# A change to a kernel

A Trainium2 kernel in raw Bass. Each change is traced through the code before it is run; then its result is given, and at the end why.

## The inputs

From the reference program:

~~~python
D_MODEL = 1024
BATCH = 1
SEQ = 512
DEPTH = 2
DEC_BATCH = 8
DEC_SEQ = 8
PAST_LEN = 256
PAGE_SIZE = 128
D_MIX = D_MODEL
D_A = D_MIX // 2
H_A = 8
DH_A = D_A // H_A
CHUNK = 128
D_B = D_MIX - D_A
H_B = 4
DV = D_B // H_B
DK = DV // 2
D_QK = H_B * 2 * DK
D_IN = 2 * D_A + 2 * D_QK + D_B
Q_BLOCK = 128
ATTN_SCALE = DK ** -0.5
NEG_INF = -1e30
N_GROUPS = 4
E_PER = 4
N_EXP = N_GROUPS * E_PER
TOP_K = 2
D_E = 256
EPS = 1e-6
kernel_name = "hymba_chunkmlp_diffattn_hmoe_step"
_drawn_inputs = setup_inputs
def setup_inputs(seed: int = 0) -> dict:
    key = jax.random.key(seed)
    ks = jax.random.split(key, 26)
    n_pages = PAST_LEN // PAGE_SIZE
    n_used = DEC_BATCH * n_pages
    n_pool = n_used + n_used // 4
    f = jnp.float32
    nrm = lambda k, shape, s: jax.random.normal(k, shape, f) * s
    gain = lambda k, shape: 1.0 + 0.02 * jax.random.normal(k, shape, f)
    page_table = jax.random.permutation(ks[4], n_pool)[:n_used].reshape(DEC_BATCH, n_pages).astype(jnp.int32)
    return {
        "x_prompt": nrm(ks[0], (BATCH, SEQ, D_MODEL), 1.0),
        "x_sample": nrm(ks[1], (DEC_BATCH, DEC_SEQ, D_MODEL), 1.0),
        "cache_k": nrm(ks[2], (DEPTH, n_pool, PAGE_SIZE, H_B, 2 * DK), 1.0),
        "cache_v": nrm(ks[3], (DEPTH, n_pool, PAGE_SIZE, H_B, DV), 1.0),
        "page_table": page_table,
        "norm1_g": gain(ks[5], (DEPTH, D_MODEL)),
        "w_in": nrm(ks[6], (DEPTH, D_MODEL, D_IN), D_MODEL ** -0.5),
        "a_vnorm_g": gain(ks[7], (DEPTH, D_A)),
        "a_ws": nrm(ks[8], (DEPTH, H_A, CHUNK, CHUNK), CHUNK ** -0.5),
        "a_bs": 1.0 + nrm(ks[9], (DEPTH, H_A, CHUNK), 0.02),
        "qn_g": gain(ks[10], (DEPTH, DK)),
        "kn_g": gain(ks[11], (DEPTH, DK)),
        "lam_q1": nrm(ks[12], (DEPTH, DK), 0.1),
        "lam_k1": nrm(ks[13], (DEPTH, DK), 0.1),
        "lam_q2": nrm(ks[14], (DEPTH, DK), 0.1),
        "lam_k2": nrm(ks[15], (DEPTH, DK), 0.1),
        "b_onorm_g": gain(ks[16], (DEPTH, DV)),
        "w_out": nrm(ks[17], (DEPTH, D_MIX, D_MODEL), D_MIX ** -0.5),
        "norm2_g": gain(ks[18], (DEPTH, D_MODEL)),
        "router_g": nrm(ks[19], (DEPTH, D_MODEL, N_GROUPS), D_MODEL ** -0.5),
        "router_e": nrm(ks[20], (DEPTH, D_MODEL, N_EXP), D_MODEL ** -0.5),
        "w_gate": nrm(ks[21], (DEPTH, N_EXP, D_MODEL, D_E), D_MODEL ** -0.5),
        "w_up": nrm(ks[22], (DEPTH, N_EXP, D_MODEL, D_E), D_MODEL ** -0.5),
        "w_down": nrm(ks[23], (DEPTH, N_EXP, D_E, D_MODEL), D_E ** -0.5),
    }
def setup_inputs(seed=0):
    import zlib
    import numpy as np
    out = dict(_drawn_inputs(seed))
    spreads = {}
    factors = {'a_vnorm_g': 8.108, 'a_bs': 9.624, 'b_onorm_g': 2.966, 'norm2_g': 4.162}
    for name, (base, spread) in spreads.items():
        noise = np.random.default_rng([zlib.crc32(name.encode()), seed]).standard_normal(out[name].shape)
        drawn = base * np.exp(spread * noise) if base else spread * noise
        out[name] = __import__('jax').numpy.asarray(drawn.astype(out[name].dtype))
    for name, factor in factors.items():
        out[name] = (out[name] * factor).astype(out[name].dtype)
    return out
~~~

## The kernel

This version passes the check below. Parts that the changes do not touch are left out, as marked.

~~~python
import math
from contextlib import ExitStack, contextmanager
import numpy as np
import concourse.bass as bass
from concourse import mybir
ALU = mybir.AluOpType
ACT = mybir.ActivationFunctionType
AX = mybir.AxisListType
F32 = mybir.dt.float32
BF16 = mybir.dt.bfloat16
P = 128
L = 2
D = 1024
KD = D // P
NT = 5
TP = 4
TOK = NT * P
PLACE = (0, 1, 2, 4, 3)
# ... lines 19 to 21 left out
NROW = NB * NS
# ... lines 23 to 45 left out
EXTRA = 12
# ... lines 47 to 61 left out
C_ROWS = slice(8 * P + 64, 8 * P + 64 + NT * 4)
# ... lines 63 to 74 left out
SLOTS = [[(0, 0, 128)], [(1, 0, 128)], [(2, 0, 128)], [(8, 0, 64), (9, 0, 64)], [(3, 0, 128)], [(10, 0, 64), (11, 0, 64)],
         [(4, 0, 96), (3, P, 32)], [(5, 0, 96), (7, 0, 32)], [(6, 0, 96), (7, 32, 32)], [(14, 0, 64), (15, 0, 64)], [(12, 0, 128)],
         [(SPILL, 0, 32), (13, 0, 96)]]
NSLOT = len(SLOTS)
# ... lines 79 to 82 left out
class Count:
# ... lines 84 to 86 left out
    def __init__(self, sem, name, totals, start=0, answers=None):
        self.sem, self.name, self.totals = sem, name, totals
        self.local, self.where = start, totals.setdefault(("where", name), {})
# ... lines 90 to 95 left out
    def inc(self, *label, by=1):
        self.local += by
        self.where[(Count.layer, *label)] = (self.local, tuple(n for n, _, _ in Count.loops))
        return self.sem, by
    def value(self, local, names):
        active = {n: i for n, i, _ in Count.loops}
        out = local
# ... lines 103 to 106 left out
    def at(self, *label, less=0):
        local, names = (self.answers or self).where.get((Count.layer, *label), (1 + less, ()))
        return self.sem, self.value(local - less + (self.begin if self.answers else 0), names)
    def now(self, more=0):
        return self.value(self.local + more, [n for n, _, _ in Count.loops])
TURNS = {"extra": EXTRA // 2 - 1}
def layers():
    for l in range(L):
        Count.layer = l
        yield l
def only_if(eng, cond, body, arrivals=(), uncounted=(), otherwise=None):
    before = {c: c.local for c in Count.every}
    with eng.If(cond):
        body()
    after = {c: c.local for c in Count.every}
    with eng.Else():
        for c in before:
            c.local = before[c]
        if not arrivals:
            eng.drain()
        if otherwise:
            otherwise()
        for c in before:
            if after[c] != c.local and c not in uncounted:
                if c in arrivals:
                    eng.wait_ge(c.sem, c.now())
                eng.sem_inc(c.sem, after[c] - c.local)
                c.local = after[c]
# ... lines 135 to 140 stand in the diff
        only_if(eng, some, body, arrivals=arrivals, uncounted=uncounted, otherwise=otherwise)
        totals[key] = {c.name: c.local - before[c] for c in before}
# ... lines 143 to 149 stand in the diff
            finish()
            more = {c: c.local - before[c] for c in before}
        if otherwise:
            otherwise()
        for c in before:
            end = before[c] + totals[key][c.name] + more[c]
# ... lines 156 to 165 stand in the diff
    ends = {c: c.local for c in Count.every}
    with eng.Else():
        for c in before:
            c.local = before[c]
        body()
        finish()
    for c in before:
        c.local = ends[c]
    eng.nop()
def extras(eng, name, n_extra, slot, done=None, otherwise=None, start=None, finish=lambda: None, carry=None, early=False, **moved):
    def pair(key, number, q):
        slot(key, 0, number, q)
        only_if(eng, n_extra > number + 1, lambda: slot(key, 1, number + 1, q), **moved)
    def others():
        with turns(eng, "extra") as q:
            only_if(eng, n_extra > q * 2 + 2, lambda: pair("x", q * 2 + 2, q), **moved)
    def first():
        if start:
            start()
        pair("e", 0, 0)
        only_if(eng, n_extra > 2, others, **moved)
        if done:
            done()
    unless(eng, name, n_extra < 1, n_extra > 0, first, finish, otherwise=otherwise, carry=carry, first=early, **moved)
@contextmanager
def turns(eng, name):
    before = {c: c.local for c in Count.every}
    with eng.Fori(0, TURNS[name]) as i:
# ... lines 194 to 196 left out
    for c in Count.every:
        if c in before and c.local != before[c]:
            c.totals[(c.name, name)] = c.local - before[c]
            c.local = before[c] + TURNS[name] * (c.local - before[c])
def program(nc, totals, d):
    Count.loops, Count.every, Count.layer = [], [], 0
    with ExitStack() as ctx:
        def sb(name, shape, dt=F32):
            return ctx.enter_context(nc.sbuf_tensor(name, shape, dt))
        def count(name, start=0, answers=None):
            return Count(ctx.enter_context(nc.semaphore(name)), name, totals, start, answers)
        h_rows = nc.dram_tensor("h_rows", [TOK, D], F32).ap()
        y_rows = nc.dram_tensor("y_rows", [2 * TOK, D], F32).ap()
# ... lines 210 to 231 left out
        g1_sb = sb("g1_sb", [P, L, KD])
# ... lines 233 to 252 left out
        y_low, y_high = (cols[:, :].rearrange("p (t n) -> p t n", t=NT) for cols in (qk, cat_cols))
# ... lines 254 to 283 left out
        stat = {}
        used = 0
        for name, w in [("ss", NT), ("rs", NT), ("ssk", 8 * NT), ("rsk", 8 * NT), ("ssa", NT), ("rsa", NT),
                        ("sso", 4 * NT), ("rso", 4 * NT), ("mx", 8), ("nb", 8), ("sm", 16), ("co", 8), ("r0", 8),
                        ("mxs", 4), ("nbs", 4), ("sms", 4), ("lam", 4), ("gm", 5), ("gs", 5), ("gw", 5),
                        ("rank", 100), ("goh", 20), ("em", 20), ("es", 20), ("ex", 80), ("ms", 8), ("rowf", 1), ("gAB", 10), ("cnt", 16), ("nov", 16), ("ovb", 16), ("vt", 5), ("size", 16), ("at", 16), ("cap", 16), ("late", 5), ("tab", 1), ("spill", 16), ("inl", 2), ("gE", 1), ("gX", 1), ("rowl", 2)]:
            stat[name] = st[:, used:used + w]
            used += w
        assert used <= 640
        ident, identb = c32[:, C_ID], c16[:, B_ID]
        FIRST = {"S0": 0, "J": 1, "T0": 2, "T1": 3, "S1": 4, "I": 5, "O": 6, "F": 7}
        full = {u: count(f"full_{u}") for u in FIRST}
        read = {u: count(f"read_{u}", 1, full[u]) for u in FIRST}
        def bank(u, k=0):
            return ps[:, FIRST[u] + k, :]
        landed = [count(f"landed_{s}") for s in range(BUFFERS)]
        piece_used = count("piece_used", CREDIT)
        x_in = [count(f"x_in{t}") for t in range(NT)]
        c32_in, c16_in = count("c32_in"), count("c16_in")
        par_in, ws_in, g1_in = count("par_in"), count("ws_in"), count("g1_in")
        kc_in, vc_in = ([count(f"{n}_in{b}") for b in range(2)] for n in ("kc", "vc"))
        kc_used, vc_used = count("kc_used", 2), count("vc_used", 2)
        pages_in = count("pages_in")
        k_stored, va_stored, v_stored, stored = count("k_stored"), count("va_stored"), count("v_stored"), count("stored")
        act_s, dve_s, pool_s = count("act_s"), count("dve_s"), count("pool_s")
        dve_c, pool_c = count("dve_c"), count("pool_c")
        pool_passed = ctx.enter_context(nc.semaphore("pool_passed"))
        x_ready = count("x_ready", NT)
        h_stored, h_last = count("h_stored"), count("h_last")
        hs_in = [count(f"hs_in{b}") for b in range(2)]
        hs_used = [count(f"hs_used{b}", 1) for b in range(2)]
        y_out = [count(f"y_out{b}") for b in range(2)]
# ... lines 316 to 321 stand in the diff
        passed = {e: ctx.enter_context(nc.semaphore(f"passed_{e}")) for e in ("sp", "act", "dve", "pe")}
        block = ctx.enter_context(nc.Block())
        GROUPS = [range(0, 1), range(1, 2), range(2, 3), range(3, 7), range(7, 11), range(11, NSLOT)]
        MAIN_GROUPS = len(GROUPS)
        GROUPS += [range(E + 4 * i, E + 4 * i + 4) for i in range(EXTRA // 4)]
        EXTRA_AT = {"e": W_LAYER, "x": W_LAYER + 2 * PER_EXPERT}
        INDEX_IN = ["I" if g < MAIN_GROUPS else "T0" for g in range(len(GROUPS))]
        INDEX_AT = {1: 3, 3: 4, 5: 5}
        PLACES_AT = {1: 3, 3: 4, 5: 5}
        BY_PRODUCTS = (NSLOT - 2, NSLOT - 1)
        LAST = [n for n, parts in enumerate(SLOTS) if parts[0][0] >= E - G][0]
# ... lines 333 to 339 stand in the diff
            return [(slice(P - sum(w for _, _, w in SLOTS[n][i:]), P - sum(w for _, _, w in SLOTS[n][i + 1:])), pos, first)
                    for i, (pos, first, _) in enumerate(SLOTS[n])]
        def columns(n):
            out, w = [], math.gcd(*(w for _, _, w in SLOTS[n]))
            for at, pos, _ in shares(n):
                begin = at.start
                while begin < at.stop:
                    out.append((slice(begin, begin + w), pos))
                    begin += w
            return out
        def weighed(n):
            return [pos for part, _, _ in SLOTS[n] for pos in (SPILL_FOR if part == SPILL else (part,))]
        USES = []
        for n in range(NSLOT + 1):
            if n < NSLOT:
                USES += [((pos, hf), (n, hf)) for hf in range(2) for pos in weighed(n)]
            if n >= 1:
                USES += [((pos, 2), (n - 1, 2)) for pos in weighed(n - 1)]
        LOADS = list(dict.fromkeys(part for part, _ in USES))
        assert len(LOADS) == W_LAYER - N_DENSE
        PIECE_AT = {part: N_DENSE + j for j, part in enumerate(LOADS)}
        LAST_USE = {part: where for part, where in USES}
        PASSED = list(dict.fromkeys(where for _, where in USES))
        FREED = {where: [part for part in LOADS if LAST_USE[part] == where] for where in PASSED}
        GONE = [part for where in PASSED for part in FREED[where]]
        STEADY, EXTRA_BUFFERS = (6, 4, 7, 5, 0, 2, 8, 3, 1, 9), (2, 3, 6, 7, 8, 9)
        FIRST_OTHER = [j for j, c in enumerate(STEADY) if c >= RING][0]
# ... lines 367 to 383 left out
        SMALL = {3: [("ss", 0)], 4: [("usT", 0)], 5: [("pT", 0)], 6: [("so", 0)], 7: [("ss", 1)], 9: [("pT", 1), ("mix", 0)], 10: [("so", 1)],
                 11: [("ss", 2)], 13: [("pT", 2), ("mix", 1)], 14: [("so", 2), ("mix", 2)], 15: [("ss", 3)],
                 16: [("mix", 3)], 17: [("pT", 3), ("wsS", 0)], 18: [("so", 3), ("mix", 4)]}
        FOLD_AT = {n - 1: g for n, works in SMALL.items() for name, g in works if name == "pT"}
        STEPS = TP * H + 3
        SAMPLE_IN = {"kv": "J", "qva": "S0"}
        SAMPLE_OUT = "J"
        SAMPLE_GATES = ((LOW, slice(0, W // 2)), (HIGH, slice(W // 2, W)))
        HEADS_IN = ("T0", "T1", "O", "T0", "T1")
        def spare_turn(n):
            return f"T{(n + 1) % 2}"
        OT = {0: "T1", 1: "T1", 2: "T0", TP - 1: "T1", TP: "T0"}
        MIX_IN = {t: "F" for t in range(NT)}
        MIX_IN[TP - 1] = spare_turn([n for n, works in SMALL.items() if ("mix", TP - 1) in works][0])
        SO_AT = {g: spare_turn(n) for n, works in SMALL.items() for name, g in works if name == "so"}
        PT_STEPS = [n for n, works in SMALL.items() for name, _ in works if name == "pT"]
        PT_AT = {g: spare_turn(n) for n, works in SMALL.items() for name, g in works if name == "pT"}
        def extra_slots(eng, name):
            eng.wait_ge(*dve_s.at("flags"))
            eng.sem_inc(passed[name], 1)
            return eng.value_load(flags[0:1, 0:1], min_val=0, max_val=EXTRA)
        @block.sync
        def _(sp):
            for c in [*read.values(), piece_used, kc_used, vc_used, x_ready, *hs_used]:
                sp.sem_inc(c.sem, c.begin)
            def x_load(t):
                n = NROW if t == TP else P
# ... lines 411 to 418 stand in the diff
                for i in range(W_LAYER):
                    if l * PER_LAYER + freed_before(i) + CREDIT > 0:
                        sp.wait_ge(piece_used.sem, l * PER_LAYER + (freed_before(i) + CREDIT))
                    if i == 2 and l == 0:
                        for t in range(1, NT):
                            x_load(t)
                        sp.dma_start(c32[:, P:NC32], d["c32"][:, P:NC32]).then_inc(*c32_in.inc(by=16))
# ... lines 426 to 432 stand in the diff
                        sp.wait_ge(*full["O"].at("o", TP - 1))
                        sp.wait_ge(*full[SO_AT[3]].at("so", 3))
                    if i == N_DENSE + FIRST_OTHER:
                        sp.wait_ge(*k_stored.at("k"))
                        sp.wait_ge(*v_stored.at("v"))
                    if i == N_DENSE + 3:
                        sp.wait_ge(*hs_in[0].at("hs", "m", 0))
                    if i == N_DENSE + 4:
                        sp.wait_ge(*h_last.at("h"))
                    if i == N_DENSE + 6:
                        sp.wait_ge(*hs_in[1].at("hs", "m", 1))
                    at = l * W_ROWS + i
                    if i >= N_DENSE:
                        pos, part = LOADS[i - N_DENSE]
                        if pos not in expert_at:
                            if not expert_at:
                                sp.wait_ge(*dve_s.at("order"))
                            expert_at[pos] = sp.value_load(order[0:1, pos:pos + 1], min_val=0, max_val=E - 1)
                        at = expert_at[pos] * PER_EXPERT + (l * W_ROWS + N_DENSE + part)
                    sp.dma_start(piece(i), d["w"][bass.DynSlice(at, 1), :, :].rearrange("a p n -> (a p) n")
                                 ).then_inc(*landed[SLOT[i]].inc("w", i, by=16))
                if l + 1 < L:
                    for b in range(2):
                        sp.wait_ge(*y_out[b].at("y", "m", last_slot(b, BY_PRODUCTS[0])))
                    sp.dma_start(y_high[:, 0, :], y_rows[0:P, :]).then_inc(*ahead_in.inc("ahead", by=16))
                    low = slice(TOK + PLACE[1] * P, TOK + PLACE[1] * P + P)
                    sp.dma_start(y_low[:, 1, :], y_rows[low, :]).then_inc(*early_in[1].inc("early", by=16))
                n_extra = extra_slots(sp, "sp")
                def load(key, b, number, q):
                    e = sp.value_load(flags[0:1, bass.DynSlice(number + 1, 1)] if key == "x" else flags[0:1, number + 1:number + 2], min_val=0, max_val=E - 1)
                    for j in range(PER_EXPERT):
                        i = EXTRA_AT[key] + b * PER_EXPERT + j
                        sp.wait_ge(piece_used.sem, l * PER_LAYER + q * (2 * PER_EXPERT) + (max(i - RING + 1, W_LAYER) + CREDIT))
                        sp.dma_start(piece(i),
                                     d["w"][bass.DynSlice(l * W_ROWS + e * PER_EXPERT + (N_DENSE + j), 1), :, :].rearrange("a p n -> (a p) n")
                                     ).then_inc(*landed[SLOT[i]].inc("w", i, by=16))
                extras(sp, "sp", n_extra, load, arrivals=landed)
            other_high()
            for t in range(NT):
                n = NROW if t == TP else P
                sp.wait_ge(x_ready.sem, L * NT + t + 1)
                sp.dma_start(d["ys"] if t == TP else d["yp"][t * P:(t + 1) * P, :], x[0:n, t, :]).then_inc(*stored.inc(by=16))
            sp.wait_ge(stored.sem, stored.now())
            sp.wait_ge(*v_stored.at("v"))
            sp.wait_ge(*va_stored.at("va"))
            sp.wait_ge(*k_stored.at("k"))
        @block.gpsimd
        def _(pool):
            nc.gpsimd.memset(half[:, :], -0.5).then_inc(*pool_c.inc("half"))
            pool.dma_start(pages[:, :], d["pages"]).then_inc(*pages_in.inc(by=16))
            def wait(sem, value):
                pool.wait_ge(sem, value)
                pool.sem_inc(pool_passed, 1)
# ... lines 486 to 499 left out
            for l in layers():
# ... lines 501 to 512 left out
                if l == 0:
                    wait(*dve_s.at("blank"))
                    for at in (0, *(TOK + t * P for t in range(NT))):
                        pool.dma_start(y_rows[at:at + P, :], blank).then_inc(*blank_out.inc(by=16))
# ... lines 517 to 583 left out
                def scatter(b, index, key, landed):
                    for u in ("J", "I") if key == ("m", NSLOT - 1) else ("O",):
                        wait(*read[u].at("down", *key))
                    rows = y_rows[0:TOK, :] if key[0] == "m" and key[1] >= LAST else y_rows
                    pool.indirect_dma_start(rows, bass.IndirectOffsetOnAxis(index, 0), y_sb[:, b, :], None,
                                            bounds_check=rows.shape[0] - 1, oob_is_err=False).then_inc(*landed.inc("y", *key, by=16))
                wait(*h_last.at("h"))
                def gather_main(m):
                    wait(*dve_s.at("rows", min(g for g, es in enumerate(GROUPS) if m in es)))
# ... lines 593 to 595 left out
                for n in range(NSLOT):
                    if n + 3 < NSLOT:
                        gather_main(n + 3)
                    if n == NSLOT - 2:
                        wait(*dve_s.at("flags"))
                        n_extra = pool.value_load(flags[0:1, 0:1], min_val=0, max_val=EXTRA)
                    if n == BY_PRODUCTS[0] and l + 1 < L:
                        wait(*ahead_in.at("ahead"))
                    scatter(n % 2, isca[:, n:n + 1], ("m", n), y_out[n % 2])
                def move(key, b, number, q):
# ... lines 606 to 618 left out
                    only_if(pool, n_extra > number + 2, next_in, uncounted=hs_inx)
                def first_extra(b):
                    gather(b, igat[:, E + b:E + b + 1], ("x0", b), hs_inx[b])
                def first_extras():
                    wait(*dve_s.at("idx", len(GROUPS) - 1))
                    first_extra(0)
                    only_if(pool, n_extra > 1, lambda: first_extra(1), uncounted=hs_inx)
                extras(pool, "pool", n_extra, move, start=first_extras, uncounted=[*hs_inx, *y_outx])
        ATT = [(i, h) for i in range(TP) for h in range(H)]
        @block.tensor
        def _(pe):
# ... lines 630 to 647 left out
            def turn_half(stage, t, hf):
                rows = x[:, t, :]
                u = f"T{hf}"
                claim(u)
                for j in range(HALF):
                    k = hf * HALF + j
                    mm(bank(u)[:, j * P:(j + 1) * P], rows[:, k * P:(k + 1) * P], ident, tr=True,
# ... lines 655 to 665 left out
            for l in layers():
                def turn_input(t, l):
# ... lines 668 to 670 left out
                    elif t == 0:
                        pe.wait_ge(x_half.sem, l)
                        turn_rows("h1", 0, (x_ready.sem, l * NT + 1))
                        return
                    turn_rows("h1", t, (x_ready.sem, l * NT + (t + 1)))
# ... lines 676 to 683 left out
                def rows(name, c, l, tiles=range(TP)):
# ... lines 685 to 704 left out
                def sample_rows(name, low, high):
# ... lines 706 to 710 left out
                    for k in range(KD):
                        for rows_at, c in ((LOW, low), (HIGH, high)):
                            if name == "qva" and c == high and k % HALF == 0:
                                arrived(2 * c + k // HALF)
                            mm(bank(u)[rows_at, :], hT[:, k, TP * P:TP * P + NROW], ring[:, SLOT[2 * c + k // HALF], (k % HALF) * W:(k % HALF + 1) * W],
                               start=(k == 0), stop=(k == KD - 1), inc=full[u].inc("z", name) if (k == KD - 1 and c == high) else None)
                    for c in (low, high) if name == "kv" else (low,):
# ... lines 718 to 728 left out
                rows("k", 0, l, range(1 if l else 0, TP))
# ... lines 730 to 733 left out
                rows("v", 1, l)
                sample_rows("kv", 0, 1)
                rows("q", 2, l)
# ... lines 737 to 1019 left out
                def index_rows(g):
# ... lines 1021 to 1023 left out
                    for n, s in enumerate(GROUPS[g]):
                        for t in range(NT):
                            ends = n == len(GROUPS[g]) - 1 and t == NT - 1
                            if s >= E:
                                mm(bank(u)[:, n * 4:n * 4 + 4], onehot[:, s % 4, t, :], rows_ofx[:, s - E, t, :],
                                   start=(t == 0), stop=(t == NT - 1), inc=full[u].inc("idx", g) if ends else None)
                                continue
                            for at, pos in columns(s):
                                mm(bank(u)[at, n * 4:n * 4 + 4], onehot[:, s % 4, t, at], rows_of[:, t, pos, :],
                                   start=(t == 0), stop=(t == NT - 1), inc=full[u].inc("idx", g) if ends and at.stop == P else None)
# ... lines 1034 to 1063 left out
                def down(b, key, parts, between=None):
                    out = ("J", "I") if key == ("m", NSLOT - 1) else ("O",)
# ... lines 1066 to 1081 left out
                    for _ in range(number):
                        pending.append((piece_used, ()))
                def flush():
                    claim("T0")
                    while pending:
                        mm(bank("T0")[:, 0:P], ident, ident, tr=True)
                def second_index(j):
                    if j == 1:
                        index_rows(1)
                for n in range(NSLOT + 1):
                    b = n % 2
                    if n == NSLOT - 2:
                        pe.wait_ge(*dve_s.at("spill"))
                        spill_in += [pe.value_load(order[0:1, E + part:E + part + 1], min_val=0, max_val=RING - 1) for part in range(PER_EXPERT)]
                    if n < NSLOT:
                        up(b, ("m", n), 0, weights(n, 0), None if n else second_index)
                        free(len(FREED[n, 0]))
                    if n == 0:
                        index_rows(2)
                    if 1 <= n < NSLOT:
                        turn_act(1 - b, ("m", n - 1))
                    if n < NSLOT:
                        up(b, ("m", n), 1, weights(n, 1))
                        free(len(FREED[n, 1]))
                    if n == 0:
                        index_rows(0)
                    if n in INDEX_AT:
# ... lines 1109 to 1114 stand in the diff
                        down(1 - b, ("m", n - 1), weights(n - 1, 2), last_turn if n == NSLOT - 1 else None)
                        free(len(FREED[n - 1, 2]))
                for hf in range(2 if l + 1 < L else 0):
                    claim(f"S{hf}")
                    for i, n in enumerate(BY_PRODUCTS):
                        pe.wait_ge(*dve_s.at("by", i))
                        pe.wait_ge(*read[("J", "I")[hf] if i else "O"].at("down", "m", n))
# ... lines 1122 to 1128 stand in the diff
                        rows("k", 0, l + 1, (0,))
                        Count.layer = l
                def slot(key, b, number, q):
                    i = EXTRA_AT[key] + b * PER_EXPERT
                    pe.reg_add(gathered[b], gathered[b], 16)
                    turn_in(b, (key, b), (hs_inx[b].sem, pe.snap(gathered[b])))
                    for hf in range(2):
                        up(b, (key, b), hf, [(slice(0, P), i + hf)])
                        free(1)
                    turn_act(b, (key, b))
                    down(b, (key, b), [(slice(0, P), i + 2)])
                    free(1)
                    flush()
                def extra_index():
                    for g in range(MAIN_GROUPS, len(GROUPS)):
                        index_rows(g)
                def carried(sem, by):
                    pe.matmul(bank("I")[0:P, 0:P], ident, ident).then_inc(sem, by)
                claim("I")
                extras(pe, "pe", n_extra, slot, start=extra_index, finish=next_tile, carry=carried)
        @block.scalar
        def _(act):
            def store_rows(t, scaled=False):
                if not scaled:
                    act.wait_ge(*dve_s.at("hn2", t))
                arrival = h_last.inc("h", by=16) if scaled else h_stored.inc("h", t, by=16)
                act.dma_start(h_rows[PLACE[t] * P:(PLACE[t] + 1) * P, :], hn2[:, t, :]).then_inc(*arrival)
# ... lines 1156 to 1162 left out
            for l in layers():
# ... lines 1164 to 1168 left out
                def square_first(t):
                    act.wait_ge(x_in[t].sem, 16)
                    act.wait_ge(x_ready.sem, l * NT + (t + 1))
# ... lines 1172 to 1316 left out
                def result(b, key, reused):
                    ends = key == ("m", NSLOT - 1)
                    act.wait_ge(*full["J" if ends else "O"].at("down", *key))
                    if reused:
                        act.wait_ge(*y_out[b].at("y", "m", last_slot(b) if key[0] in "ex" else key[1] - 2))
                    if ends:
# ... lines 1323 to 1327 left out
                def low_load(t, arrival):
                    rows = NROW if t == TP else P
                    act.dma_start(y_low[0:rows, t, :], y_rows[TOK + PLACE[t] * P:TOK + PLACE[t] * P + rows, :]).then_inc(*arrival)
                for n in range(NSLOT + 1):
                    if 1 <= n < NSLOT:
                        act_turned((n - 1) % 2, ("m", n - 1))
                    if n < NSLOT:
                        silu(n % 2, ("m", n))
                    if n == 2:
                        logits_exp()
                    if n == LAST + 1:
                        for b in range(2):
                            act.wait_ge(*y_out[b].at("y", "m", last_slot(b, LAST)))
                        for t in lows_early(l):
                            if l + 1 == L or t == 0:
                                low_load(t, early_in[t].inc("early", by=16))
                    if n == NSLOT - 1:
                        act_turned(n % 2, ("m", n))
                    if n >= 1:
                        result((n - 1) % 2, ("m", n - 1), n >= 3)
                n_extra = extra_slots(act, "act")
                def slot(key, b, number, q):
                    silu(b, (key, b))
                    act_turned(b, (key, b))
                    result(b, (key, b), True)
                    act.reg_add(scattered[b], scattered[b], 16)
                    act.wait_ge(y_outx[b].sem, act.snap(scattered[b]))
                    act.sem_inc(passed["act"], 1)
                def high_load(t):
                    n = NROW if t == TP else P
                    act.dma_start(y_high[0:n, t, :], y_rows[PLACE[t] * P:PLACE[t] * P + n, :]).then_inc(*high_in[t].inc("high", by=16))
                def scattered_mains():
# ... lines 1360 to 1366 stand in the diff
                        if t < NT:
                            if t in lows_early(l):
                                act.wait_ge(*dve_s.at("low", t))
# ... lines 1370 to 1383 stand in the diff
        def _(dve):
            vec = nc.vector
            def link(ins):
                ins.then_inc(*dve_c.inc())
                dve.wait_ge(dve_c.sem, dve_c.now())
            vec.memset(x[NROW:P, TP, :], 0.0)
            vec.memset(v[LOW, TP, :], 0.0)
            vec.memset(blank, 0.0).then_inc(*dve_s.inc("blank"))
            def constants():
                dve.wait_ge(c32_in.sem, 16)
                dve.wait_ge(c16_in.sem, 16)
                vec.tensor_copy(c16[:, :], cat_cols[:, 0:NC16]).then_inc(*dve_s.inc("init"))
                rows = c32[:, C_ROWS].rearrange("p (t c) -> p t c", c=4)
                vec.tensor_copy(rows_of[:, :, :, :], rows.unsqueeze(2).to_broadcast([P, NT, E + 1, 4]))
                vec.tensor_copy(rows_ofx[:, :, :, :], rows.unsqueeze(1).to_broadcast([P, EXTRA, NT, 4]))
            def norm_tile(stage, stage_r, gain):
                def scaled(t):
                    dve.wait_ge(*pool_c.at(stage_r, t))
                    vec.tensor_scalar(hn2[:, t, :] if stage == "h2" else hn[:, t % 2, :], x[:, t, :], stat["rs"][:, t:t + 1], None, ALU.mult).then_inc(*dve_s.inc("hn" + stage[1], t))
                def turned(t, halves=(0, 1)):
                    for hf in halves:
                        dve.wait_ge(*full[f"T{hf}"].at("x" if stage == "h2" else stage, t, hf))
                        g = gain[:, hf * HALF:(hf + 1) * HALF].unsqueeze(2).to_broadcast([P, HALF, P])
                        vec.tensor_tensor(hT[:, hf * HALF:(hf + 1) * HALF, t * P:(t + 1) * P],
                                          bank(f"T{hf}").rearrange("p (j t) -> p j t", j=HALF), g, ALU.mult).then_inc(*read[f"T{hf}"].inc("x" if stage == "h2" else stage, t, hf))
                return scaled, turned
            def groups(ap, n, w):
# ... lines 1411 to 1415 left out
            for l in layers():
# ... lines 1417 to 1780 left out
                def index(g):
# ... lines 1782 to 1787 left out
                    vec.tensor_scalar(igat[:, s0:s0 + n], work[:, 0:n], SKIP, None, ALU.add).then_inc(*dve_s.inc("rows", g))
                    for i, s in enumerate(BY_PRODUCTS if l + 1 < L else ()):
# ... lines 1790 to 1796 left out
                def main_group(g):
# ... lines 1798 to 1801 left out
                    for i, s in enumerate(BY_PRODUCTS if l + 1 < L else ()):
# ... lines 1803 to 1828 left out
                def gate_values():
# ... lines 1830 to 1843 left out
                    for a, sel in enumerate((selA, selB)):
                        link(vec.tensor_tensor(work, g80, sel, ALU.mult))
                        link(vec.tensor_reduce(stat["gAB"][:, a * NT:(a + 1) * NT], work.rearrange("p (t e) -> p t e", t=NT), AX.X, ALU.add))
                def late_gates():
                    late, lower = stat["late"], stat["gAB"][:, NT:2 * NT]
# ... lines 1849 to 1852 left out
                    if l + 1 == L:
                        return
                    here, past, gate = stat["gE"], stat["gX"], stat["gAB"][:, 0:1]
# ... lines 1856 to 1862 left out
                def spill_place(over, cap):
                    mine, before, sums, may = stat["spill"], stat["nov"], stat["vt"], stat["ovb"]
# ... lines 1865 to 1870 left out
                    link(vec.tensor_reduce(before, pairs, AX.X, ALU.add))
                    link(vec.scalar_tensor_tensor(mine, before, 0.5, mine, ALU.is_lt, ALU.mult))
                    link(vec.tensor_tensor(before, mine, may, ALU.mult))
                    link(vec.tensor_reduce(sums[:, 0:1], before, AX.X, ALU.add))
# ... lines 1875 to 1879 left out
                    link(vec.tensor_tensor(before, mine, cap, ALU.mult))
                    link(vec.tensor_reduce(sums[:, 1:2], before, AX.X, ALU.add))
# ... lines 1882 to 1887 left out
                def extra_plan():
# ... lines 1889 to 1903 left out
                    end = cmpB.rearrange("p n j -> p (n j)")[:, 0:EXTRA * E].rearrange("p (s e) -> p s e", s=EXTRA)
# ... lines 1905 to 1908 left out
                    link(vec.tensor_tensor(end, nov.unsqueeze(1).to_broadcast([P, EXTRA, E]), slots, ALU.is_gt))
                    link(vec.tensor_tensor(own, own, end, ALU.mult))
# ... lines 1911 to 1925 left out
                def add_rows(t, gate, rows, arrival):
                    n = NROW if t == TP else P
                    dve.wait_ge(*arrival)
                    return vec.scalar_tensor_tensor(x[0:n, t, :], rows[0:n, t, :], gate[0:n, :], x[0:n, t, :], ALU.mult, ALU.add)
                def add_low(t):
                    add_rows(t, stat["gAB"][:, NT + t:NT + t + 1], y_low, early_in[t].at("early")).then_inc(*dve_s.inc("low", t))
# ... lines 1932 to 1946 left out
                for n in range(NSLOT):
# ... lines 1948 to 1961 left out
                    if n + 1 < NSLOT:
# ... lines 1963 to 1967 left out
                for t in LOW_AT[NSLOT - 1]:
                    if t in lows_early(l):
                        add_low(t)
                n_extra = extra_slots(dve, "dve")
                if l + 1 < L:
                    add_rows(0, stat["gE"], y_high, ahead_in.at("ahead")).then_inc(*dve_s.inc("ahead"))
                    dve.wait_ge(*dve_s.at("ahead"))
                for hf in range(2 if l + 1 < L else 0):
                    dve.wait_ge(*full[f"S{hf}"].at("by", hf))
                    cols = x[:, 0, hf * W:(hf + 1) * W]
                    vec.scalar_tensor_tensor(cols, bank(f"S{hf}"), stat["gAB"][:, 0:1], cols, ALU.mult, ALU.add).then_inc(*read[f"S{hf}"].inc("by", hf))
                def first_ready():
                    if l + 1 == L:
                        return
                    dve.sem_inc(*x_half.inc())
                    dve.sem_inc(*x_ready.inc())
                def slot(key, b, number, q):
                    in_turned(b, (key, b))
                    gated(b, (key, b))
                def add_late():
                    if l + 1 < L:
                        for hf in range(2):
                            dve.wait_ge(*read[f"S{hf}"].at("by", hf))
                        link(add_rows(0, stat["gX"], y_high, high_in[0].at("high")))
                    for t in range(NT):
                        link(add_rows(t, stat["late"][:, t:t + 1], y_low, low_in[t].at("low") if t in lows_early(l) else early_in[t].at("early")))
                def extra_index():
                    for g in range(MAIN_GROUPS, len(GROUPS)):
                        extra_group(g)
# ... lines 1997 to 2003 stand in the diff
                        if l + 1 < L:
                            Count.layer = l + 1
                            turned(0)
                            Count.layer = l
                        else:
                            add_high(0)
# ... lines 2010 to 2016 stand in the diff
                            sums("k", 0)
                        if t >= 2:
                            turned(t - 1)
# ... lines 2020 to 2025 stand in the diff
def layout(a):
    f = np.float32
    def blocks(w):
        k, n = w.shape
        return w.reshape(k // (HALF * P), HALF, P, n // W, W).transpose(3, 0, 2, 1, 4).reshape(-1, P, PIECE)
    w_in, w_out = a["w_in"], a["w_out"]
    w = np.empty((L * W_ROWS, P, PIECE), f)
    for l in range(L):
        parts = w[l * W_ROWS:(l + 1) * W_ROWS]
        cols = blocks(w_in[l])
        for i, c in enumerate((3, 4, 2, 0, 1)):
            parts[2 * i:2 * i + 2] = cols[2 * c:2 * c + 2]
        parts[N_IN:N_DENSE] = blocks(w_out[l])
        for e in range(E):
            at = N_DENSE + PER_EXPERT * e
            parts[at:at + 2] = blocks(np.concatenate([a["w_gate"][l, e], a["w_up"][l, e]], axis=1))
            parts[at + 2] = a["w_down"][l, e].reshape(2, P, D).transpose(1, 0, 2).reshape(P, 2 * D)
    par = np.zeros((L, P, NPAR), f)
    def put(name, value):
        par[:, :, PAR[name]] = value
    put("g2", a["norm2_g"].reshape(L, KD, P).transpose(0, 2, 1))
    put("qn", np.concatenate([a["qn_g"], a["qn_g"]], axis=1)[:, :, None])
    put("on", a["b_onorm_g"][:, :, None])
    for l in range(L):
        init = 0.8 - 0.6 * math.exp(-0.3 * l)
        par[l, :, PAR["init"]] = init
# ... lines 2052 to 2055 left out
    bs = a["a_bs"].reshape(L, 4, 2, P).transpose(0, 2, 1, 3).reshape(L, 2, 4 * P)
    put("bs", np.repeat(bs, DHA, axis=1))
    router = np.concatenate([a["router_g"], a["router_e"]], axis=2)
    par[:, :, PAR["router"].start:PAR["router"].start + KD * 20] = router.reshape(L, KD, P, 20).transpose(0, 2, 1, 3).reshape(L, P, KD * 20)
# ... lines 2060 to 2083 left out
    rows = np.zeros((P, NT, 4))
    rows[:, :, 0], rows[:, :, 1], rows[:, :, 2] = r[:, None], P * np.array(PLACE)[None, :], -SKIP
    c32[:, C_ROWS] = rows.reshape(P, -1)
# ... lines 2087 to 2099 left out
        at = B_SAMPLE.start + g * P
# ... lines 2101 to 2104 left out
    return {
        "xp": a["x_prompt"].reshape(4 * P, D), "xs": a["x_sample"].reshape(NROW, D),
        "w": w, "par": par, "g1": a["norm1_g"].reshape(L, KD, P).transpose(2, 0, 1), "ws": a["a_ws"].transpose(0, 3, 1, 2),
        "ck": a["cache_k"].transpose(0, 1, 4, 3, 2).reshape(L * NPOOL, P, H, P),
        "cv": a["cache_v"].reshape(L * NPOOL, P, W),
# ... lines 2110 to 2116 left out
def kernel(**inputs):
# ... lines 2118 to 2126 left out
    return (o["yp"].reshape(1, 4 * P, D), o["ys"].reshape(NB, NS, D), o["kp"].reshape(L, 1, 4 * P, H, 2 * DK),
            o["vp"].reshape(L, 1, 4 * P, H, DV), o["ks"].reshape(L, NB, NS, H, 2 * DK), o["vs"].reshape(L, NB, NS, H, DV),
            o["cvs"].reshape(L, NB, NS, HA * DHA))
~~~

## The check

Each version is built for the chip and then run in the instruction-level simulator with its race detector on. The run must end, and the outputs must be finite and agree with the reference within bounds. A version can fail by a data race, a semaphore race, a deadlock, NaN or inf, wrong values, a read of memory that it has not written, or a refusal by the build. The simulator fills memory that was never written with NaN and refuses most reads of bytes that still belong to an earlier tile.

## Change 1, to the kernel above

~~~diff
--- before.py
+++ after.py
@@ -135,6 +135,21 @@
     eng.nop()
 def unless(eng, name, none, some, body, finish, arrivals=(), uncounted=(), otherwise=None, carry=None, first=False):
     before = {c: c.local for c in Count.every}
+    if carry:
+        with eng.If(some):
+            body()
+            ends = {c: c.local for c in before}
+            finish()
+        with eng.Else():
+            for c in before:
+                c.local = before[c]
+            for c in before:
+                if ends[c] != c.local and c not in uncounted:
+                    carry(c.sem, ends[c] - c.local)
+                    c.local = ends[c]
+            finish()
+        eng.nop()
+        return
     totals = Count.every[0].totals
     key = ("branch", name, Count.layer)
     if key not in totals:
@@ -143,7 +158,7 @@
         finish()
         return
     with eng.If(none):
-        if not arrivals and not carry:
+        if not arrivals:
             eng.drain()
         more = {c: 0 for c in before}
         if first:
@@ -156,10 +171,7 @@
             if end != c.local and c not in uncounted:
                 if c in arrivals:
                     eng.wait_ge(c.sem, c.now())
-                if carry:
-                    carry(c.sem, end - c.local)
-                else:
-                    eng.sem_inc(c.sem, end - c.local)
+                eng.sem_inc(c.sem, end - c.local)
                 c.local = end
         if not first:
             finish()
@@ -316,6 +328,7 @@
         hs_inx = [count(f"hs_inx{b}") for b in range(2)]
         y_outx = [count(f"y_outx{b}") for b in range(2)]
         rows_done = count("rows_done")
+        side_in = {t: count(f"side_in{t}") for t in (1, 3)}
         early_in, low_in, high_in = ([count(f"{n}_in{t}") for t in range(NT)] for n in ("early", "low", "high"))
         id_in, blank_out = count("id_in"), count("blank_out")
         x_half, ahead_in = count("x_half"), count("ahead_in")
@@ -333,7 +346,8 @@
         LOW_AT = {LAST + 1: (0, 1), LAST + 2: (2, 3, 4)}
         def lows_early(l):
             return range(2 if l + 1 < L else NT)
-        HIGH_BY_SP = (1, 3)
+        def high_by_sp(l):
+            return () if l + 1 < L else (1, 3)
         def last_slot(b, below=NSLOT):
             return max(n for n in range(below) if n % 2 == b)
         def shares(n):
@@ -411,8 +425,8 @@
                 sp.dma_start(x[0:n, t, :], d["xs"] if t == TP else d["xp"][t * P:(t + 1) * P, :]).then_inc(*x_in[t].inc(by=16))
             def other_high():
                 sp.wait_ge(*rows_done.at("rows"))
-                for t in HIGH_BY_SP:
-                    sp.dma_start(y_high[:, t, :], y_rows[PLACE[t] * P:PLACE[t] * P + P, :]).then_inc(*high_in[t].inc("high", by=16))
+                for t in high_by_sp(l):
+                    sp.dma_start(y_high[:, t, :], y_rows[PLACE[t] * P:PLACE[t] * P + P, :]).then_inc(*side_in[t].inc("high", by=16))
             x_load(0)
             for l in layers():
                 expert_at = {}
@@ -426,7 +440,6 @@
                         sp.dma_start(cat_cols[:, 0:NC16], d["c16"]).then_inc(*c16_in.inc(by=16))
                     elif i == 2:
                         Count.layer = l - 1
-                        other_high()
                         sp.wait_ge(*high_in[TP].at("high"))
                         Count.layer = l
                     if i == N_DENSE:
@@ -1109,6 +1122,8 @@
                         index_rows(INDEX_AT[n])
                     if n + 1 < NSLOT:
                         turn_in(1 - b, ("m", n + 1), hs_in[1 - b].at("hs", "m", n + 1))
+                    if n == NSLOT:
+                        n_extra = extra_slots(pe, "pe")
                     if n >= 1:
                         def last_turn():
                             turn_act(b, ("m", NSLOT - 1))
@@ -1122,7 +1137,6 @@
                         mm(bank(f"S{hf}"), late_hot[i], y_sb[:, n % 2, hf * W:(hf + 1) * W], start=(i == 0), stop=(i == 1),
                            inc=full[f"S{hf}"].inc("by", hf) if i else None)
                 flush()
-                n_extra = extra_slots(pe, "pe")
                 def next_tile():
                     if l + 1 < L:
                         Count.layer = l + 1
@@ -1360,7 +1374,8 @@
                     for b in range(2):
                         act.wait_ge(*y_out[b].at("y", "m", last_slot(b)))
                     act.wait_ge(*full["O"].at("down", "x", 1))
-                    act.sem_inc(*rows_done.inc("rows"))
+                    if l + 1 == L:
+                        act.sem_inc(*rows_done.inc("rows"))
                 def load_again():
                     scattered_mains()
                     for t in range(NT + 2):
@@ -1370,14 +1385,14 @@
                                 low_load(t, low_in[t].inc("low", by=16))
                             else:
                                 low_load(t, early_in[t].inc("early", by=16))
-                        if t >= 2 and t - 2 not in HIGH_BY_SP:
+                        if t >= 2 and t - 2 not in high_by_sp(l):
                             high_load(t - 2)
                 def load_high():
                     scattered_mains()
                     for t in range(int(l + 1 < L), NT):
                         if t not in lows_early(l):
                             low_load(t, early_in[t].inc("early", by=16))
-                        if t not in HIGH_BY_SP:
+                        if t not in high_by_sp(l):
                             high_load(t)
                 extras(act, "act", n_extra, slot, done=load_again, otherwise=load_high)
         @block.vector
@@ -1997,7 +2012,7 @@
                         index(g)
                 extras(dve, "dve", n_extra, slot, done=add_late, start=extra_index, finish=first_ready, early=True)
                 def add_high(t):
-                    add_rows(t, stat["gAB"][:, t:t + 1], y_high, high_in[t].at("high")).then_inc(*x_ready.inc())
+                    add_rows(t, stat["gAB"][:, t:t + 1], y_high, (side_in if t in high_by_sp(l) else high_in)[t].at("high")).then_inc(*x_ready.inc())
                 scaled, turned = norm_tile("h1", "rs1", g1_sb[:, min(l + 1, L - 1), :])
                 for t in range(NT + 1):
                     if t == 0:
@@ -2010,7 +2025,6 @@
                     elif t < NT:
                         if t not in lows_early(l):
                             add_low(t)
-                        add_high(t)
                     if l + 1 < L:
                         Count.layer = l + 1
                         if t == NT:
@@ -2020,6 +2034,8 @@
                         if t == NT:
                             sums("k", 1)
                         Count.layer = l
+                    if 0 < t < NT:
+                        add_high(t)
         return totals
 _SHAPES = [("yp", (4 * P, D)), ("ys", (NROW, D)), ("kp", (L, TP, P, W)), ("vp", (L, TP, P, W)), ("ks", (L, NROW, W)),
            ("vs", (L, NROW, W)), ("cvs", (L, NROW, W))]
~~~

### Trace

1. Hunks in order.
 - `unless`: new `carry` path, `If(some)` body and finish, `Else` carry and finish; old carry lines removed.
 - `side_in`: two new semaphores, tiles 1 and 3.
 - `HIGH_BY_SP` becomes `high_by_sp(l)`: empty in layer 0, (1, 3) in layer 1.
 - `other_high`: increments `side_in`; its call at `i == 2` of layer 1 is removed.
 - TensorE: `extra_slots(pe, "pe")` moves into the slot loop at `n == NSLOT`.
 - ScalarE: `rows_done` only in the last layer; it loads high tiles 1 and 3 in layer 0.
 - VectorE: `add_high` selects the semaphore, and for tiles 1 to 4 moves after `turned(t - 1)`.

2. The carry path. Only the TensorE call passes `carry`, with no `arrivals`, no `uncounted` and no `otherwise`. Take a count whose local is 40 and which the body raises by 6. In `If(some)` it reaches 46, `ends` keeps 46, and finish adds, say, 2 for 48. In `Else`, local returns to 40, `carry(c.sem, 6)` sets 46, and finish gives 48. Both branches leave 48, and each label of finish is recorded with one value. The old path likewise carried first and then ran finish, since `first` is False for TensorE, so the increments are the same.

3. Does the new early `return` starve a reader of `totals[key]`? The key is `("branch", name, Count.layer)` with name "pe", and the printed readers are in `unless` itself, which the carry path never reaches. `turns` stores its own totals under `(c.name, name)` inside the body, still traced. The `If`/`Else` pair has the form that `only_if` uses. This suspicion closes.

4. Are the carried matmuls legal? `pe.matmul(bank("I")[0:P, 0:P], ident, ident).then_inc(sem, by)` writes bank I, and `claim("I")` stands before `extras`. The Trainium skill's PSUM page asks that an increment be attached to the producing engine instruction and not to a sequencer instruction; the carry does so. No drain stood on this path before either, since the old test was `not arrivals and not carry`.

5. `extra_slots` at `n == NSLOT`. It waits for `dve_s.at("flags")` before `down` of slot 11 instead of after it. Could `flags` need that `down`? VectorE's own `extra_slots` follows its loop over `range(NSLOT)`, and waits for the same label before the "by" steps. At n = 12 TensorE has issued both `up` halves of slot 11 and, through `last_turn`, its `turn_act`. The printed reader of the down banks is ScalarE's `result`. VectorE's body lines are left out, so the exact place of `flags` is not printed. GpSimd waits for `flags` at `n == NSLOT - 2`, ahead of `scatter` of slot 10, which points to an early producer. Nothing printed gives a cycle. The name `n_extra` is always bound, as the loop reaches 12.

6. The load side in layer 0. `high_by_sp(0)` is `()`, so `load_high` issues tiles 1 to 4 and `load_again` issues 0 to 4, each with +16 on `high_in[t]`. In the branch without extras, `high_in[1]` goes 0 to 16 in `otherwise`, and in the branch with extras 0 to 16 in `done`: same value and same label. The missing tile 0 increment is made up by `eng.sem_inc`, as already coded. VectorE waits for `high_in[1].at("high")` = 16, the full DMA count. Before the loads, `scattered_mains` waits for both `y_out` and for the last extra `down`; these are the waits that formerly reached the sync queue through `rows_done`.

7. The load side in layer 1. `rows_done` is incremented once, in layer 1, and `other_high` runs after the loop with `Count.layer` = 1 and `l` = 1, so it waits for 1. The closure reads `l` from the enclosing function at call time, so `high_by_sp(1)` is (1, 3). It raises `side_in[1]` and `side_in[3]` to 16 each; VectorE in layer 1 selects `side_in` for exactly those tiles, and `high_in` for 0, 2 and 4. ScalarE skips 1 and 3. Each tile's `"high"` label has one writer per layer.

8. The removed sync call took a `rows_done` wait with it. What remains at `i == 2` is `sp.wait_ge(*high_in[TP].at("high"))` for layer 0. ScalarE issues that load last, after `scattered_mains`, so the remaining wait implies the removed one. The removed loads had no completion wait on the sync queue itself, so no memory order on tiles 1 and 3 is lost: VectorE's `add_high` consumes them.

9. VectorE order, layer 0. t = 0: `turned(0)`. t = 1: `add_low` is skipped because 1 is early, then `add_high(1)`, `x_ready` = 7 counting the start of 5 and the `first_ready` increment. t = 2: `add_low(2)`, `turned(1)`, `add_high(2)`. t = 4: `add_low(4)`, `turned(3)`, `add_high(4)`, `x_ready` = 10. t = 5: `sums("k", 0)`, `turned(4)`, `sums("k", 1)`. TensorE's turn of tile 1 waits for `l * NT + (t + 1)` = 5 + 2 = 7, which trip 1 supplied before `turned(1)` waits. The direct chain has no cycle: each `turned(t - 1)` needs the increment of the previous trip.

10. Can an indirect chain close? It would need another engine to wait for tile t before it frees something TensorE needs for turning tile t - 1. ScalarE's `square_first(t)` does wait for `x_ready` of tile t, and its place among its PSUM evacuations is left out, as is the body of `rows`. The printed lines show no such need: the turn uses banks T0 and T1, released by `turned` itself.

11. Does `y_high`, which is the storage of `qk`, get overwritten before the later add? The projection of K of tile 1 can now begin before `add_high(2)`. The projection of K of tile 0 could already begin before `add_high(1)` to `add_high(4)` in the old order. With a tile-major layout K of tile 1 falls in the already added tile 1; with K first in tiles of 512, it falls in `y_high` tile 0. Neither touches tile 2. The layout of `qk` is left out; no overlap follows from the print.

12. Same-engine neighbours: `add_low(2)` writes x of tile 2, and `turned(1)` writes hT and reads PSUM, so the read of x in `add_high(2)` comes farther from its producer than before. In the last layer `turned` does not run and the adds keep their order.

13. Weighing: counts, labels and branch totals balance, and each moved load has its completion wait. The riskiest new order is `add_high(t)` behind `turned(t - 1)`; `turn_rows("h1", t, (x_ready.sem, l * NT + (t + 1)))`, taken for tile t - 1, rules out a direct hang there, since it asks only for the tile of the previous trip. The forecast is a pass, with a hang through the omitted ScalarE order as the remaining risk.

Verdict before the run: it passes the check (chance of passing: 77 in 100).

### Result

The version passed the check.

## Why change 1 passed

A near version deadlocked:

~~~text
DeadlockException: Deadlock detected!
simulate(): machine quiescent with 7 timeline(s) still parked — deadlock:
  Core 0: DVE waits for SP, SP waits for PE, PE waits for DVE.
  The program has branches, so an instruction said to be still to come may never run.
  Core 0: DVE is stuck at I-11461 (TensorScalarPtr, kernel.py:1943): high_in1 (Sem179) is 16 and must be >= 32. SP I-1817 (DMACopy, kernel.py:428) would add 16, but comes 255 instructions after I-958, where SP is stuck.
[cut]
~~~

From that version to this one:

~~~diff
--- before.py
+++ after.py
@@ -329,4 +329,5 @@
         y_outx = [count(f"y_outx{b}") for b in range(2)]
         rows_done = count("rows_done")
+        side_in = {t: count(f"side_in{t}") for t in (1, 3)}
         early_in, low_in, high_in = ([count(f"{n}_in{t}") for t in range(NT)] for n in ("early", "low", "high"))
         id_in, blank_out = count("id_in"), count("blank_out")
@@ -426,5 +427,5 @@
                 sp.wait_ge(*rows_done.at("rows"))
                 for t in high_by_sp(l):
-                    sp.dma_start(y_high[:, t, :], y_rows[PLACE[t] * P:PLACE[t] * P + P, :]).then_inc(*high_in[t].inc("high", by=16))
+                    sp.dma_start(y_high[:, t, :], y_rows[PLACE[t] * P:PLACE[t] * P + P, :]).then_inc(*side_in[t].inc("high", by=16))
             x_load(0)
             for l in layers():
@@ -2012,5 +2013,5 @@
                 extras(dve, "dve", n_extra, slot, done=add_late, start=extra_index, finish=first_ready, early=True)
                 def add_high(t):
-                    add_rows(t, stat["gAB"][:, t:t + 1], y_high, high_in[t].at("high")).then_inc(*x_ready.inc())
+                    add_rows(t, stat["gAB"][:, t:t + 1], y_high, (side_in if t in high_by_sp(l) else high_in)[t].at("high")).then_inc(*x_ready.inc())
                 scaled, turned = norm_tile("h1", "rs1", g1_sb[:, min(l + 1, L - 1), :])
                 for t in range(NT + 1):
~~~

The place that could most easily break is the semaphore behind `add_high`. In layer 0 the scalar queue now loads high tiles 1 and 3; in layer 1 the sync queue loads them.

`Count.inc` adds to one running `local` and files the sum under `(Count.layer, *label)`. The printed program writes the whole sync block, both layers, before the scalar block. Wait values therefore follow writing order, not run order.

In the near version both queues used `high_in[t]`. Sync's layer 1 load was written first and filed as 16; the scalar queue's layer 0 load came next and was filed as 32. At run time the layer 0 load arrives first and gives 16. The message fits exactly: `high_in1 (Sem179) is 16 and must be >= 32`, with the missing 16 in an SP `DMACopy` 255 instructions beyond where SP is stuck. SP waits for PE and PE for DVE, so the ring closes; the part of the message shown does not name PE's wait, likely an `x_ready` one.

Here `side_in[t]` takes the sync loads and `high_in[t]` the scalar loads, and `add_high` picks by `high_by_sp(l)`. For tiles 1 and 3 each label is 16, reached by its own load. In the earlier kernel `HIGH_BY_SP` kept tiles 1 and 3 on sync in both layers, so one queue fed each count. The rule comes from the code; the message confirms it.

On a chip. No chip run of this version is shown, and a pass in the simulator leaves that open.

The trace in hindsight. The forecast was right. Steps 6 and 7 decided it: `high_in[1]` reaches 16 in layer 0, `side_in[1]` and `side_in[3]` reach 16 in layer 1, and `add_high` selects the matching one. They checked one writer per tile and layer, but did not say why two semaphores are needed: label values follow the order in which engine blocks are written. Step 11 is false in its premise: `y_low, y_high = (cols[:, :].rearrange("p (t n) -> p t n", t=NT) for cols in (qk, cat_cols))` makes `qk` the storage of `y_low` and `cat_cols` that of `y_high`. The read that moved is thus of `cat_cols`, and the step's reasoning about K in `qk` does not bear on it.

Step 5 rested on the unprinted place of `flags` and step 10 on the unprinted ScalarE order; the next layer's writers of `cat_cols`, which step 11 should have asked about, are not printed. The pass settles in the simulator that the moved `extra_slots` and the later `add_high` form no hang, and that no race was reported there.

To carry over. When a load moves to another queue in only some layers, and wait values are counted while the engine blocks are written one after another, check that each count is still raised by a single queue, or that writing order equals run order.
